# A change to a kernel

A Trainium2 kernel in raw Bass. Each change is traced through the code before it is run; then its result is given, and at the end why.

## The inputs

From the reference program:

~~~python
D_MODEL = 1024
BATCH = 1
SEQ = 512
DEPTH = 1
HEAD_DIM = 64
A_HEADS = 8
A_WIDTH = A_HEADS * HEAD_DIM
DECAY_LORA = 64
ICLR_LORA = 64
GATE_LORA = 160
GN_EPS = 64e-5
B_HEADS = 8
B_WIDTH = B_HEADS * HEAD_DIM
MOBA_BLOCK = 256
MOBA_TOP_K = 3
MOBA_Q_CHUNK = 16
FFN_HIDDEN = ((8 * D_MODEL // 3 + 255) // 256) * 256
RMS_EPS = 1e-6
SHIFT_WIDTH = 3 * A_WIDTH + DECAY_LORA + ICLR_LORA + GATE_LORA
PROJ_WIDTH = SHIFT_WIDTH + 3 * B_WIDTH + 2 * D_MODEL
kernel_name = "hybrid_rwkv7_moba_gated_block"
_drawn_inputs = setup_inputs
def setup_inputs(seed: int = 0) -> dict:
    key = jax.random.key(seed)
    ks = jax.random.split(key, 22)
    L = DEPTH
    f32 = jnp.float32
    def nrm(k, shape, scale):
        return jax.random.normal(k, shape, f32) * scale
    return {
        "x": nrm(ks[0], (BATCH, SEQ, D_MODEL), 1.0),
        "norm_mix_g": 1.0 + nrm(ks[1], (L, D_MODEL), 0.02),
        "w_in": nrm(ks[2], (L, D_MODEL, PROJ_WIDTH), D_MODEL ** -0.5),
        "mu_shift": jax.random.uniform(ks[3], (L, SHIFT_WIDTH), f32),
        "w0": jax.random.uniform(ks[4], (L, A_WIDTH), f32, -6.0, 0.0),
        "w_decay_up": nrm(ks[5], (L, DECAY_LORA, A_WIDTH), 0.5 * DECAY_LORA ** -0.5),
        "a0": nrm(ks[6], (L, A_WIDTH), 0.5),
        "w_iclr_up": nrm(ks[7], (L, ICLR_LORA, A_WIDTH), ICLR_LORA ** -0.5),
        "w_gate_up": nrm(ks[8], (L, GATE_LORA, A_WIDTH), GATE_LORA ** -0.5),
        "k_k": 0.85 + nrm(ks[9], (L, A_WIDTH), 0.05),
        "k_a": 1.0 + nrm(ks[10], (L, A_WIDTH), 0.05),
        "r_k": nrm(ks[11], (L, A_HEADS, HEAD_DIM), 0.1),
        "ln_x_w": 1.0 + nrm(ks[12], (L, A_WIDTH), 0.02),
        "ln_x_b": nrm(ks[13], (L, A_WIDTH), 0.02),
        "w_up_a": nrm(ks[14], (L, A_WIDTH, D_MODEL), A_WIDTH ** -0.5),
        "w_up_b": nrm(ks[15], (L, B_WIDTH, D_MODEL), B_WIDTH ** -0.5),
        "w_o": nrm(ks[16], (L, D_MODEL, D_MODEL), D_MODEL ** -0.5),
        "norm_ffn_g": 1.0 + nrm(ks[17], (L, D_MODEL), 0.02),
        "w_ffn_in": nrm(ks[18], (L, D_MODEL, 2 * FFN_HIDDEN), D_MODEL ** -0.5),
        "w_ffn_out": nrm(ks[19], (L, FFN_HIDDEN, D_MODEL), FFN_HIDDEN ** -0.5),
        "norm_final_g": 1.0 + nrm(ks[20], (D_MODEL,), 0.02),
    }
def setup_inputs(seed=0):
    import zlib
    import numpy as np
    out = dict(_drawn_inputs(seed))
    spreads = {}
    factors = {'norm_mix_g': 3.801,
     'w_decay_up': 7.212,
     'k_k': 27.079,
     'k_a': 3.041,
     'ln_x_w': 61.998,
     'ln_x_b': 59.278,
     'norm_ffn_g': 11.659,
     'norm_final_g': 8.763}
    for name, (base, spread) in spreads.items():
        noise = np.random.default_rng([zlib.crc32(name.encode()), seed]).standard_normal(out[name].shape)
        drawn = base * np.exp(spread * noise) if base else spread * noise
        out[name] = __import__('jax').numpy.asarray(drawn.astype(out[name].dtype))
    for name, factor in factors.items():
        out[name] = (out[name] * factor).astype(out[name].dtype)
    return out
~~~

## The kernel

This version passes the check below. Parts that the changes do not touch are left out, as marked.

~~~python
from contextlib import ExitStack
import concourse.bass as bass
from concourse import mybir
F32 = mybir.dt.float32
F32R = mybir.dt.float32r
U32 = mybir.dt.uint32
ALU = mybir.AluOpType
ACT = mybir.ActivationFunctionType
AX = mybir.AxisListType
P = 128
D = 1024
T = 512
KD = D // P
TT = T // P
HD = 64
AW = 512
NP_ = AW // P
NH = AW // HD
GL = 160
GH = GL // 2
# ... lines 21 to 28 left out
C_WD, C_GD = 1536, 1664
C_Q = 1824
# ... lines 31 to 38 stand in the diff
U_WO = 51
# ... lines 40 to 45 stand in the diff
_at = 0
for _n, _k in (("mu", 12), ("mu_wa", 1), ("mu_g", 2), ("w0", 4), ("a0", 4), ("k_k", 4), ("k_a", 4),
               ("r_k", 4), ("ln_w", 4), ("ln_b", 4), ("g_mix", 8), ("g_ffn", 8)):
    PC[_n] = (_at, _k)
    _at += _k
NPAR = _at
def build(nc, x, norm_mix_g, w_in, mu_shift, w0, w_decay_up, a0, w_iclr_up, w_gate_up, k_k, k_a, r_k,
# ... lines 53 to 55 left out
    w_in, w_up_a, w_up_b, w_o = w_in[0], w_up_a[0], w_up_b[0], w_o[0]
    w_ffn_in, w_ffn_out = w_ffn_in[0], w_ffn_out[0]
    with ExitStack() as ctx:
        at = [(nc.sbuf_base + 31) // 32 * 32]
        top = [0]
        def sb(name, shape, dt=F32):
            t = nc.alloc_sbuf_tensor_at(name, shape, dt, offset=at[0])
            n = 4
            for s in shape[1:]:
                n *= s
            at[0] += (n + 31) // 32 * 32
            top[0] = max(top[0], at[0])
            assert at[0] <= nc.sbuf_usable_end, (name, at[0])
            return t
        def sem(name):
            return ctx.enter_context(nc.semaphore(name))
        PS = ctx.enter_context(nc.psum_tensor("PS", [P, 8, 512], F32))
        ident = sb("ident", [P, P])
        blk1 = sb("blk1", [P, P])
        par = sb("par", [P, NPAR])
        omka = sb("omka", [P, 4])
        hT_hi = sb("hT_hi", [P, KD, T], F32R)
        hT_lo = sb("hT_lo", [P, KD, T], F32R)
        wraw = sb("wraw", [P, NRAW, 1024])
        w_hi = sb("w_hi", [P, NSPL, 1024], F32R)
        w_lo = sb("w_lo", [P, NSPL, 1024], F32R)
        ss = sb("ss", [P, 3, TT])
        rstd = sb("rstd", [P, 3, TT])
        base = at[0]
# ... lines 85 to 90 stand in the diff
        prow = sb("prow", [P, P])
        tmpi = sb("tmpi", [P, P])
        at[0] = mixers
        rkvT = sb("rkvT", [P, 12, T])
        wupda = sb("wupda", [P, AW])
        wupg = sb("wupg", [GH, 2, AW])
        loraT = sb("loraT", [P, T])
        gdT = sb("gdT", [GH, 2, T])
        m_st = sb("m_st", [P, P])
        m_si = sb("m_si", [P, 2, P])
# ... lines 101 to 111 stand in the diff
        V_tok = sb("V_tok", [P, AW])
        B_tok = sb("B_tok", [P, AW])
# ... lines 114 to 146 left out
        at[0] = mixers
# ... lines 148 to 150 left out
        V_b = sb("V_b", [P, TT, AW])
# ... lines 152 to 163 left out
        at[0] = mixed
# ... lines 165 to 169 left out
        at[0] = base
# ... lines 171 to 176 left out
        at[0] = base
        xn2 = sb("xn2", [P, TT, D])
        junk2 = sb("junk2", [P, D])
        at[0] = base
# ... lines 181 to 185 left out
        w_loaded = [sem(f"w_loaded{i}") for i in range(NRAW)]
        w_hi_ready = sem("w_hi_ready")
        w_lo_ready = sem("w_lo_ready")
        w_used = sem("w_used")
# ... lines 190 to 204 left out
        hlo_ready = sem("hlo_ready")
        raw_ready = sem("raw_ready")
        rawd_ready = sem("rawd_ready")
        mixed_ready = sem("mixed_ready")
        lora_ready = sem("lora_ready")
        zeros_ready = sem("zeros_ready")
# ... lines 211 to 214 left out
        nrm2_ready = sem("nrm2_ready")
# ... lines 216 to 219 left out
        sg_ready = sem("sg_ready")
        a_ready = sem("a_ready")
# ... lines 222 to 246 left out
        bonv_ready = sem("bonv_ready")
        gate_mm = sem("gate_mm")
        gate_ready = sem("gate_ready")
# ... lines 250 to 257 left out
        yT_ready = sem("yT_ready")
# ... lines 259 to 261 left out
        vb_ready = sem("vb_ready")
# ... lines 263 to 286 left out
        prod_ready = sem("prod_ready")
# ... lines 288 to 295 left out
        def pc(name, i=0, n=None):
            o, k = PC[name]
            return par[:, o + i:o + i + (k if n is None else n)]
        def wide(col, n=P):
            return col.unsqueeze(2).to_broadcast([P, col.shape[1], n])
        def first(t, b):
# ... lines 302 to 307 stand in the diff
        @block.sync
        def _(sp):
            def start_unit(u, fourth):
                slot = fourth % NRAW
                if not isinstance(u, int) or u >= NRAW:
                    sp.wait_ge(w_lo_ready, u - NRAW + 1)
                return slot
            def load_cols(u, fourth, w, c0, n=P, k0=0):
                slot = start_unit(u, fourth)
                dst = wraw[:, slot, 0:8 * n].rearrange("p (k c) -> p k c", k=8)
                src = w.rearrange("(k p) c -> p k c", p=P)
                for h in range(2):
                    sp.dma_start(dst[:, 4 * h:4 * h + 4, :], src[:, 4 * h:4 * h + 4, bass.ds(c0, n)])\
                      .then_inc(w_loaded[slot], 16)
            def load_rows(u, fourth, w, r0):
                slot = start_unit(u, fourth)
                for h in range(2):
                    sp.dma_start(wraw[:, slot, 512 * h:512 * h + 512],
# ... lines 326 to 343 stand in the diff
                for h in range(2):
                    sp.dma_start(wraw[:, slot, 512 * h:512 * h + 512],
                                 w_in[(2 * j + h) * P:(2 * j + h + 1) * P, C_VB:C_VB + AW])\
                      .then_inc(w_loaded[slot], 16)
            sp.wait_ge(yalo_ready, TT)
            for t in range(TT):
                sp.dma_start(x2[:, t, :], xd[:, t, :]).then_inc(x_again, 16)
            for p in range(NP_):
                load_cols(U_QK + 2 * p, U_QK + 2 * p, w_in, C_Q + P * p)
                load_cols(U_QK + 2 * p + 1, U_QK + 2 * p + 1, w_in, C_KB + P * p)
            with sp.Fori(1, 3) as i1:
                for m in range(4):
                    u = U_GU - 12 + 12 * i1 + 3 * m
                    f = U_GU + 3 * m
                    load_cols(u, f, w_in, C_GA - 4 * P + (4 * i1 + m) * P)
                    load_cols(u + 1, f + 1, w_in, C_GB - 4 * P + (4 * i1 + m) * P)
                    slot = start_unit(u + 2, f + 2)
                    dst = wraw[:, slot, :].rearrange("p (k c) -> p k c", k=8)
# ... lines 362 to 378 left out
            sp.wait_ge(w_used, N_UNITS)
            sp.dma_start(gfin[:], norm_final_g.partition_broadcast(P)).then_inc(gfin_loaded, 16)
            for t in range(TT):
                sp.wait_ge(fin_ready, t + 1)
                sp.dma_start(outd[:, t, :], fin[:, t % 2, :]).then_inc(out_done[t % 2], 16)
            for i in range(2):
                sp.wait_ge(out_done[i], 16 * TT // 2)
        @block.gpsimd
        def _(pool):
# ... lines 388 to 394 left out
            rows = ((mu_shift[0, 0:1536], "mu", P), (mu_shift[0, C_WD:C_WD + P], "mu_wa", P),
                    (mu_shift[0, C_GD:C_GD + GL], "mu_g", GH), (w0[0], "w0", P), (a0[0], "a0", P),
                    (k_k[0], "k_k", P), (k_a[0], "k_a", P), (r_k[0].rearrange("h d -> (h d)"), "r_k", P),
                    (ln_x_w[0], "ln_w", P), (ln_x_b[0], "ln_b", P), (norm_mix_g[0], "g_mix", P),
                    (norm_ffn_g[0], "g_ffn", P))
            for src, name, wdt in rows:
                o, k = PC[name]
                pool.dma_start(prow[o:o + k, 0:wdt], src.rearrange("(r c) -> r c", c=wdt)).then_inc(par_loaded, 16)
            link(pool.memset(tmpi[:], 1.0))
            link(pool.affine_select(out=ident[:], in_=tmpi[:], compare_op=ALU.is_equal, fill=0.0, base=0,
                                    pattern=[[-1, P]], channel_multiplier=1))
            link(pool.memset(blk1[:], 0.0))
# ... lines 407 to 415 stand in the diff
            link(pool.memset(m_si[:], 1.0))
            for i in range(2):
                link(pool.affine_select(out=m_si[:, i, :], in_=m_si[:, i, :], compare_op=ALU.is_ge, fill=0.0,
                                        base=i - 1, pattern=[[1, P]], channel_multiplier=-1))
# ... lines 420 to 422 left out
            for li, b in enumerate([1] + LEVELS[:-1]):
# ... lines 424 to 426 left out
                link(pool.affine_select(out=f, in_=f, compare_op=ALU.is_ge, fill=0.0, base=-b,
                                        pattern=[[-2 * b, nq], [0, b]], channel_multiplier=1))
                link(pool.affine_select(out=f, in_=f, compare_op=ALU.is_ge, fill=0.0, base=2 * b - 1,
                                        pattern=[[2 * b, nq], [0, b]], channel_multiplier=-1))
                link(pool.memset(v[:, :, 1, :], 0.0))
                link(pool.affine_select(out=lmask[:, li, :], in_=lmask[:, li, :], compare_op=ALU.not_equal, fill=1.0,
                                        base=0, pattern=[[-1, P]], channel_multiplier=1))
            for fill, base_ in ((-1.0, 0), (1.0, -1)):
                if fill < 0:
# ... lines 436 to 443 stand in the diff
            pool.memset(MT_rb[:, :, 1, :], 0.0)
            pool.memset(LK_rk[:], 0.0).then_inc(zeros_ready, 1)
            def keys(c):
# ... lines 447 to 452 stand in the diff
                par_ = c % 2
                cs = slice(c * P, (c + 1) * P)
                r_c, k_c = rkvT[:, 0:4, cs], rkvT[:, 4:8, cs]
                pool.wait_ge(a_ready, c + 1)
                link(pool.tensor_tensor(kp[:], aT[:], wide(pc("k_a")), ALU.mult))
# ... lines 458 to 460 left out
                link(pool.tensor_tensor(X[:], X[:], wide(x63[:]), ALU.subtract))
                pool.tensor_tensor(sg[:], X[:], sg[:], ALU.subtract).then_inc(P_ready, 1)
# ... lines 463 to 469 left out
                pool.tensor_tensor(Bt[:], Bt[:], En[:], ALU.mult)
# ... lines 471 to 476 stand in the diff
                    pool.wait_ge(bonus_mm, c)
# ... lines 478 to 484 left out
                pool.tensor_tensor(rk[:], rk[:], wide(pc("r_k")), ALU.mult).then_inc(rk_ready, 1)
# ... lines 486 to 503 left out
            def after_y3(c):
                pool.wait_ge(yT_ready, c + 1)
                pool.wait_ge(bonv_ready, c + 1)
                link(pool.tensor_tensor(yT[:], yT[:], bonv[:], ALU.add))
                pool.wait_ge(gate_ready, c + 1)
# ... lines 509 to 528 left out
            link(pool.affine_select(out=dist[:], in_=sc[:, 0, :], compare_op=ALU.is_ge, fill=BIG, base=T - P,
                                    pattern=[[-1, T]], channel_multiplier=1))
# ... lines 531 to 536 left out
            with pool.Fori(0, KD // 2) as i:
# ... lines 538 to 542 left out
        def _(act):
            def split_hi(u, fourth):
                s = fourth % NRAW
                act.wait_ge(w_loaded[s], (u - fourth % NRAW) // NRAW * 32 + 32 if isinstance(u, int)
# ... lines 547 to 553 stand in the diff
                    act.wait_ge(ss_ready, which * TT + t)
                act.activation(junk_[:], src[:, t, :], ACT.Square, accum_out=ss[:, which, t:t + 1])\
                   .then_inc(ss_ready, 1)
            def std(k):
                act.wait_ge(ms_ready, k + 1)
                act.activation(rstd[:, k // TT, k % TT:k % TT + 1], ss[:, k // TT, k % TT:k % TT + 1], ACT.Sqrt)\
# ... lines 560 to 564 left out
            split_hi(0, 0)
            split_hi(1, 1)
            def h_hi(which, name):
                for k in range(KD):
                    act.wait_ge(xT_ready, which * KD + k + 1)
                    if which == 0 and k == 0:
                        act.wait_ge(par_ready, 1)
# ... lines 572 to 597 stand in the diff
                    ins = act.activation(sg[:, p, :], cols(2, "p (a b) -> p a b", b=P)[:, p, :], ACT.Sigmoid,
                                         bias=pc("w0", p, 1))
                ins.then_inc(sg_ready, 1)
                act.wait_ge(za_mm, c + 1)
                if c:
                    act.wait_ge(B_K_ready, c)
                for p in range(NP_):
                    ins = act.activation(aT[:, p, :], cols(3, "p (a b) -> p a b", b=P)[:, p, :], ACT.Sigmoid,
                                         bias=pc("a0", p, 1))
                ins.then_inc(a_ready, 1)
            def exps(c):
                act.wait_ge(X_ready, c + 1)
                if c > 1:
                    act.wait_ge(gg_ready, c - 1)
                act.activation(gmid[:], x63[:], ACT.Exp, scale=-CDEC).then_inc(gmid_ready, 1)
                act.wait_ge(P_ready, c + 1)
                if c:
                    act.wait_ge(kkE_R_ready, c)
                    act.wait_ge(rk_ready, c)
                act.activation(Ep[:], X[:], ACT.Exp, scale=-CDEC)
                act.activation(En[:], X[:], ACT.Exp, scale=CDEC)
                act.activation(Ee[:], sg[:], ACT.Exp, scale=-CDEC).then_inc(E_ready, 1)
            def norms(c):
                act.wait_ge(nrm2_ready, c + 1)
                act.activation(rinv[:], rinv[:], ACT.Sqrt).then_inc(nrm_ready, 1)
            def tokens(c):
                for i, (dst, bank) in enumerate(((V_tok, 2), (B_tok, 3), (K_tok, 0))):
# ... lines 625 to 628 left out
                    act.activation(dst[:], PS[:, bank, :], ACT.Copy).then_inc(tok_ready, 1)
            def merge(c, li, half):
# ... lines 631 to 635 left out
                if li < 5:
                    act.activation(first(Tm[:, hs, :], b), z[:, 0], ACT.Copy)
                    act.activation(second(TmT[:, hs, :], b), z[:, 1], ACT.Copy).then_inc(T_ready, 1)
                else:
                    act.activation(TmT[0:HD, hs, HD:P], PS[0:HD, 6 + half, 0:256].rearrange("p (h d) -> p h d", d=HD),
                                   ACT.Copy).then_inc(T_ready, 1)
            def minus_u(c):
                for half in range(2):
# ... lines 644 to 647 left out
                    act.activation(U_sb[:, 4 * half:4 * half + 4, :],
                                   PS[:, 6 + half, 0:256].rearrange("p (h d) -> p h d", d=HD), ACT.Copy,
                                   scale=-1.0).then_inc(U_ready, 1)
            def gate_out(c):
# ... lines 652 to 654 left out
                act.activation(gsb[:].rearrange("p a b -> p (a b)"), PS[:, 3, :], ACT.Copy).then_inc(gate_ready, 1)
# ... lines 656 to 658 left out
            def y_affine(c):
# ... lines 660 to 662 left out
                for p in range(NP_):
                    ins = act.activation(yT[:, p, :], cols(1, "p (a b) -> p a b", b=P)[:, p, :], ACT.Identity,
                                         bias=pc("ln_b", p, 1), scale=pc("ln_w", p, 1))
                ins.then_inc(yT_ready, 1)
# ... lines 667 to 675 stand in the diff
                if c:
# ... lines 677 to 679 left out
                if more:
                    sigmoids(c + 1)
                merge(c, 1, 0)
                merge(c, 1, 1)
                if more:
                    norms(c + 1)
# ... lines 686 to 691 left out
                if more:
                    exps(c + 1)
                for li in range(4, 6):
                    merge(c, li, 0)
                    merge(c, li, 1)
# ... lines 697 to 710 stand in the diff
                    split_hi(u + 2, u + 2)
                    act.wait_ge(w_used, u + 1)
                    if p >= 2:
                        act.wait_ge(s_done, 8 * (p - 1))
                    act.activation(dst[:, p % 2, :], PS[:, i, :], ACT.Copy, scale=scale).then_inc(qk_ready, 1)
# ... lines 716 to 730 left out
            def ob_hi(p):
                act.wait_ge(obf_ready, p + 1)
                act.activation(obT_hi[:, p, :], obf[:], ACT.Copy).then_inc(obhi_ready, 1)
# ... lines 734 to 746 left out
            with act.Fori(0, 2) as i:
                for m in range(4):
# ... lines 749 to 751 left out
                    for g in range(2):
                        split_hi(u + 2 + g, f + 2 + g)
                        act.wait_ge(w_used, u + g + 1)
# ... lines 755 to 766 left out
            with act.Fori(0, FT // 2) as i:
                for j in range(2):
# ... lines 769 to 771 left out
                    act.wait_ge(w_used, u + 1)
                    act.activation(sgf[:, j, :], PS[:, 2 * j, :], ACT.Sigmoid).then_inc(sgf_ready, 1)
                    split_hi(u + 3, f + 3)
                    act.wait_ge(prod_ready, 2 * i + j + 3)
                    act.activation(act_hi[:, bass.ds(2 * i + j, 1), :], prod[:, j:j + 1, :], ACT.Copy)\
                       .then_inc(acthi_ready, 1)
            with act.Fori(0, (FT - 2) // 4) as i:
                for j in range(4):
                    split_hi(U_FO + 2 + 4 * i + j, U_FO + 2 + j)
            act.wait_ge(w_used, N_UNITS)
            for m in range(1, KD, 2):
                act.activation(zT[:, m, :], PS[:, m, :], ACT.Copy).then_inc(zT_ready, 1)
# ... lines 784 to 787 left out
        def _(dve):
# ... lines 789 to 792 left out
                dve.wait_ge(dve_order, n[0])
# ... lines 794 to 800 stand in the diff
                dve.wait_ge(ss_ready, k + 1)
                s = ss[:, which, t:t + 1]
                dve.tensor_scalar(s, s, 1.0 / D, RMS_EPS, ALU.mult, ALU.add).then_inc(ms_ready, 1)
            def norm(src, dst, which, t):
# ... lines 805 to 809 left out
                if dst is not None:
                    dve.tensor_scalar(dst[:, t, :], src[:, t, :], r, None, ALU.mult).then_inc(xn_ready, 1)
            def h_lo(which, name):
                for k in range(KD):
                    dve.wait_ge(hhi_ready, which * KD + k + 1)
                    dve.scalar_tensor_tensor(out=hT_lo[:, k, :], in0=PS[:, k, :], scalar=pc(name, k, 1),
                                             in1=hT_hi[:, k, :].bitcast(F32), op0=ALU.mult, op1=ALU.subtract)\
                       .then_inc(hlo_ready, 1)
            dve.wait_ge(par_T, 1)
            dve.tensor_copy(par[:], PS[:, 7, 0:NPAR]).then_inc(par_ready, 1)
            dve.wait_ge(par_ready, 1)
            dve.tensor_scalar(omka[:], pc("k_a"), -1.0, 1.0, ALU.mult, ALU.add).then_inc(omka_ready, 1)
            for t in range(TT):
# ... lines 823 to 853 stand in the diff
                   .then_inc(nrm2_ready, 1)
            def key_norm2(c):
                dve.wait_ge(nrm_ready, c + 1)
                dve.reciprocal(rinv[:], rinv[:]).then_inc(rinv_ready, 1)
            def decay_sums(c):
                dve.wait_ge(sg_ready, c + 1)
                if c:
                    dve.wait_ge(E_ready, c)
                link(dve.tensor_tensor_scan(X[:].rearrange("p a b -> p (a b)"), resets[:],
                                            sg[:].rearrange("p a b -> p (a b)"), 0.0, ALU.mult, ALU.add))
                if c:
                    dve.wait_ge(gmid_ready, c)
                dve.tensor_copy(x63[:], X[:, :, HD - 1]).then_inc(X_ready, 1)
            def scores(c):
                for q in range(10):
# ... lines 869 to 872 left out
                    if q < 2:
                        dst = M_ts[:, 4 * odd:4 * odd + 4, :]
                        mask = m_st[:].unsqueeze(1).to_broadcast([P, 4, P])
                        src = cols(q % 4, "p (h t) -> p h t", h=4)
                    else:
                        h = 4 * odd + 2 * ((q - 2) % 4 // 2)
                        dst = (MT_rb if q < 6 else LK_rk)[:, h:h + 2]
                        mask = m_si[:].unsqueeze(1).to_broadcast([P, 2, 2, P])
                        src = cols(q % 4, "p (h k t) -> p h k t", h=2, k=2)
                    dve.copy_predicated(out=dst, mask=mask.bitcast(U32), data=src).then_inc(score_ready, 1)
# ... lines 883 to 908 left out
            def bonus(c):
# ... lines 910 to 912 left out
                dve.tensor_tensor(bonv[:], cols(2, "p (a b) -> p a b", b=P), rkvT[:, 8:12, c * P:(c + 1) * P],
                                  ALU.mult).then_inc(bonv_ready, 1)
# ... lines 915 to 942 left out
            def ya_lo(c):
                cs = slice(c * P, (c + 1) * P)
# ... lines 945 to 954 stand in the diff
                first_merge(c)
# ... lines 956 to 959 left out
                if more:
                    key_norm(c + 1)
                    decay_sums(c + 1)
                merge(c, 2, 0)
                merge(c, 2, 1)
                if more:
                    key_norm2(c + 1)
# ... lines 967 to 976 left out
                    state(c)
# ... lines 978 to 985 stand in the diff
                    u = U_QK + 2 * p + i
                    split_lo(u + 2, u + 2)
            def score_bias(h, t):
# ... lines 989 to 994 left out
                dve.tensor_tensor_reduce(sc[:, k % 2, 0:w], PS[:, 2 + k % 2, 0:w], alibi[:, h % 2, T - w:T],
# ... lines 996 to 1029 left out
            dve.memset(ss[:, 0, 0:1], 0.0).then_inc(gmul_ready, 2)
            with dve.Fori(0, 2) as i:
                for m in range(4):
# ... lines 1033 to 1036 left out
                    for g in range(3):
                        split_lo(u + 2 + g, f + 2 + g)
                    dve.wait_ge(sgate_ready, 2 * k + 2)
                    dve.wait_ge(w_used, u + 3)
# ... lines 1041 to 1043 left out
                    dve.tensor_tensor(mixT_lo[:, bass.ds(k, 1), :], msum[:, m % 2:m % 2 + 1, :],
                                      mixT_hi[:, bass.ds(k, 1), :].bitcast(F32), ALU.subtract)\
# ... lines 1046 to 1051 stand in the diff
                dve.tensor_tensor(x2[:, t, :].rearrange("p (a b) -> p a b", a=2),
                                  x2[:, t, :].rearrange("p (a b) -> p a b", a=2), PS[:, 2 * t:2 * t + 2, :],
                                  ALU.add).then_inc(x2_ready, 1)
            for t in range(TT):
# ... lines 1056 to 1062 stand in the diff
                    f = U_FI + 2 * j
                    k = 2 * i + j
                    split_lo(u + 2, f + 2)
                    dve.wait_ge(sgf_ready, k + 1)
                    dve.tensor_tensor(gact[:, j, :], sgf[:, j, :], PS[:, 2 * j, :], ALU.mult).then_inc(gact_ready, 1)
                    split_lo(u + 3, f + 3)
                    dve.wait_ge(gact_ready, k + 1)
                    dve.wait_ge(w_used, u + 2)
                    dve.tensor_tensor(prod[:, j, :], gact[:, j, :], PS[:, 2 * j + 1, :], ALU.mult)\
                       .then_inc(prod_ready, 1)
                    dve.wait_ge(acthi_ready, k + 1)
                    dve.tensor_tensor(act_lo[:, bass.ds(k, 1), :], prod[:, j:j + 1, :],
                                      act_hi[:, bass.ds(k, 1), :].bitcast(F32), ALU.subtract)\
                       .then_inc(actlo_ready, 1)
            with dve.Fori(0, (FT - 2) // 4) as i:
                for j in range(4):
                    split_lo(U_FO + 2 + 4 * i + j, U_FO + 2 + j)
            dve.wait_ge(w_used, N_UNITS)
# ... lines 1081 to 1096 left out
        def _(pe):
            def three(out_, a_hi, a_lo, b_hi, b_lo, start, stop):
                pe.matmul(out_, a_hi, b_hi, start=start, stop=False)
                pe.matmul(out_, a_hi, b_lo, start=False, stop=False)
                return pe.matmul(out_, a_lo, b_hi, start=False, stop=stop)
            def project(u, fourth, bank, width=P, act_=(hT_hi, hT_lo), k0=0, nk=KD, fresh=None):
                q = fourth % NSPL
                for k in range(nk):
                    if fresh is not None:
                        pe.wait_ge(hlo_ready, fresh + k + 1)
                    w = slice((k0 + k) * width, (k0 + k + 1) * width)
                    ins = three(PS[0:width, bank, :], w_hi[:, q, w], w_lo[:, q, w], act_[0][:, k, :],
                                act_[1][:, k, :], k == 0, k == nk - 1)
                return ins
            def take(u):
                pe.wait_ge(w_lo_ready, u + 1)
            def transposes(which, src):
                for t in range(TT):
                    pe.wait_ge(xn_ready, which * TT + t + 1)
                    for k in range(KD):
# ... lines 1117 to 1119 left out
            pe.wait_ge(consts, 1)
            pe.wait_ge(par_loaded, 16 * 12)
# ... lines 1122 to 1141 stand in the diff
                    pe.wait_ge(tok_ready, 3 * c)
                else:
                    pe.wait_ge(lora_ready, 2)
                    pe.wait_ge(lora_w_loaded, 48)
                for p in range(NP_):
                    ins = pe.matmul(PS[:, 2, p * P:(p + 1) * P], wupda[0:HD, p * P:(p + 1) * P], loraT[0:HD, cs],
                                    start=True, stop=True)
                ins.then_inc(z_mm, 1)
                for p in range(NP_):
                    ins = pe.matmul(PS[:, 3, p * P:(p + 1) * P], wupda[HD:P, p * P:(p + 1) * P], loraT[HD:P, cs],
                                    start=True, stop=True)
# ... lines 1153 to 1160 stand in the diff
                par_ = c % 2
                pe.wait_ge(B_K_ready, c + 1)
                pe.wait_ge(kkE_R_ready, c + 1)
                def bank_free(q):
                    if q >= 4:
                        pe.wait_ge(score_ready, 10 * c + q - 3)
# ... lines 1167 to 1173 stand in the diff
                    for i in range(4 if q < 2 else 2):
                        for odd in range(2):
# ... lines 1176 to 1232 left out
            def solve(c):
# ... lines 1234 to 1250 left out
                pe.wait_ge(sg_ready, min(c + 2, TT))
                pe.matmul(PS[:, 2, :], blk1[:], rk[:].rearrange("p a b -> p (a b)"), start=True, stop=True)\
                  .then_inc(bonus_mm, 1)
                pe.wait_ge(a_ready, min(c + 2, TT))
# ... lines 1255 to 1267 left out
            def state(c):
                pe.wait_ge(U_ready, 2 * c + 2)
                if c + 1 < TT:
                    pe.wait_ge(nrm2_ready, c + 2)
# ... lines 1272 to 1278 left out
            def outputs(c):
                par_ = c % 2
                if c:
                    pe.wait_ge(yT_ready, c)
# ... lines 1283 to 1294 left out
            def y_T(c):
                pe.wait_ge(yn_ready, c + 1)
                if c + 1 < TT:
                    pe.wait_ge(score_ready, 10 * (c + 1) + 10)
                for p in range(NP_):
# ... lines 1300 to 1307 stand in the diff
                scores(c)
                tokens(c)
                if c:
                    y_T(c - 1)
                for li in range(6):
# ... lines 1313 to 1316 left out
                    if more and li == 0:
                        lora(c + 1)
                    if more and li == 1:
                        key_norm(c + 1)
# ... lines 1321 to 1331 stand in the diff
                for kk_ in range(2):
                    k = 2 * j + kk_
# ... lines 1334 to 1340 stand in the diff
                for i in range(2):
                    u = U_QK + 2 * p + i
# ... lines 1343 to 1350 stand in the diff
                r = slice(HD * (h % 2), HD * (h % 2) + HD)
                if t == 0:
                    pe.wait_ge(qk_ready, 2 * (h // 2) + 2)
                if k >= 2:
# ... lines 1355 to 1360 stand in the diff
                t = k % TT
# ... lines 1362 to 1367 left out
            def values(k):
# ... lines 1369 to 1372 left out
                for j in range(t + 1):
                    ins = pe.matmul(PS[:, 6, t * HD:(t + 1) * HD], PT[:, k % 2, j, :],
                                    V_b[:, j, h * HD:(h + 1) * HD], start=j == 0, stop=j == t)
# ... lines 1376 to 1400 left out
            with pe.Fori(0, 2) as i:
                for m in range(4):
# ... lines 1403 to 1406 left out
                    for g in range(2):
# ... lines 1408 to 1410 left out
                        project(u + g, f + g, b + g).then_inc(w_used, 1)
# ... lines 1412 to 1414 left out
                    ins.then_inc(w_used, 1)
            def by_rows(u, fourth, k, start, stop):
                q = fourth % NSPL
                take(u)
                for t in range(TT):
                    ts = slice(t * P, (t + 1) * P)
# ... lines 1421 to 1424 left out
                ins.then_inc(w_used, 1)
            pe.wait_ge(mixlo_ready, KD)
# ... lines 1427 to 1430 left out
            with pe.Fori(0, FT // 2) as i:
                for j in range(2):
                    k = 2 * i + j
                    for g in range(2):
# ... lines 1435 to 1437 left out
                        if g == 0:
                            pe.wait_ge(prod_ready, k + 1)
                        project(u, f, 2 * j + g, fresh=KD if j == g == 0 else None).then_inc(w_used, 1)
            def down(u, fourth, k, start, stop):
# ... lines 1442 to 1448 left out
                ins.then_inc(w_used, 1)
# ... lines 1450 to 1455 left out
            pe.wait_ge(zT_ready, KD)
# ... lines 1457 to 1478 left out
~~~

## The check

Each version is built for the chip and then run in the instruction-level simulator with its race detector on. The run must end, and the outputs must be finite and agree with the reference within bounds. A version can fail by a data race, a semaphore race, a deadlock, NaN or inf, wrong values, a read of memory that it has not written, or a refusal by the build. The simulator fills memory that was never written with NaN and refuses most reads of bytes that still belong to an earlier tile. The race detector takes semaphore waits and drains, with what follows from them, as order. Queue order serves between TensorE's matmuls and transposes, except in the row-tile case below; on another engine it does not order a compute instruction's write after an earlier compute instruction's read, whatever the distance. It also counts as data races, when nothing orders them, two engines on one PSUM bank and 32-partition quadrant, reads included; two matmuls from different row tiles of one tiling mode into one bank and quadrant; and two Pool instructions in which different Q7 cores both read or both write the same 16 partitions, the cores being counted from each operand's start partition. A wait on an engine's compute instruction covers its earlier compute instructions. Most reads of SBUF or PSUM bytes last written under another tensor's name are refused, padding included.

## Change 1, to the kernel above

~~~diff
--- before.py
+++ after.py
@@ -31,8 +31,8 @@
 C_KB, C_VB = C_Q + 512, C_Q + 1024
 C_GA = C_Q + 1536
 C_GB = C_GA + D
-U_RKV = 0
-U_LORA = 12
+U_LORA = 0
+U_RKV = 3
 U_VB = 15
 U_QK = 19
 U_GU = 27
@@ -40,6 +40,9 @@
 U_FI = 59
 U_FO = 103
 N_UNITS = U_FO + FT
+N_SHIFT = 15
+RKV_TILE = [4, 5, 6, 7, 0, 1, 2, 3, 8, 9, 10, 11]
+VB_BANK = [0, 5, 6, 7]
 NRAW = 4
 NSPL = 2
 PC = {}
@@ -85,6 +88,12 @@
         yaT_hi = sb("yaT_hi", [P, NP_, T], F32R)
         yaT_lo = sb("yaT_lo", [P, NP_, T], F32R)
         mixers = at[0]
+        at[0] = base
+        raw = sb("raw", [P, 2, 516])
+        rawd = sb("rawd", [P, 2, 512])
+        lmix = sb("lmix", [P, 3, 512])
+        assert at[0] <= mixers
+        at[0] = mixers
         xt = sb("xt", [P, TT, D])
         xn = sb("xn", [P, TT, D])
         junk = sb("junk", [P, D])
@@ -101,11 +110,6 @@
         lmask = sb("lmask", [P, 6, P])
         umask = sb("umask", [P, HD])
         resets = sb("resets", [P, 4 * P])
-        chunk0 = at[0]
-        raw = sb("raw", [P, 2, 516])
-        rawd = sb("rawd", [P, 2, 512])
-        lmix = sb("lmix", [P, 3, 512])
-        at[0] = chunk0
         kkE_R = sb("kkE_R", [P, 2, NP_, 2, P])
         Bt = sb("Bt", [P, NP_, P])
         Kt = sb("Kt", [P, NP_, P])
@@ -302,6 +306,10 @@
             return t.rearrange("p h (q two r) -> p h q two r", two=2, r=b)[:, :, :, 0, :]
         def second(t, b):
             return t.rearrange("p h (q two r) -> p h q two r", two=2, r=b)[:, :, :, 1, :]
+        def unit_width(u):
+            return KD * GH if isinstance(u, int) and u in (U_LORA + 1, U_LORA + 2) else 1024
+        def shift_bank(u):
+            return 4 + u % 2 if u else 0
         def cols(bank, shape, **k):
             return PS[:, bank, :].rearrange(shape, **k)
         block = ctx.enter_context(nc.Block())
@@ -326,18 +334,16 @@
                                  w[bass.ds(r0, P), 512 * h:512 * h + 512]).then_inc(w_loaded[slot], 16)
             for t in range(TT):
                 sp.dma_start(xt[:, t, :], xd[:, t, :]).then_inc(x_loaded[t], 16)
-            for j in range(NRAW):
-                load_cols(U_RKV + j, U_RKV + j, w_in, P * j)
+            load_cols(U_LORA, U_LORA, w_in, C_WD)
+            for h in range(2):
+                load_cols(U_LORA + 1 + h, U_LORA + 1 + h, w_in, C_GD + GH * h, n=GH)
+            load_cols(U_RKV, U_RKV, w_in, RKV_TILE[0] * P)
             sp.wait_ge(xT_ready, KD)
             sp.dma_start(wupda[0:HD, :], w_decay_up[0]).then_inc(lora_w_loaded, 16)
             sp.dma_start(wupda[HD:P, :], w_iclr_up[0]).then_inc(lora_w_loaded, 16)
             sp.dma_start(wupg[:], w_gate_up[0].rearrange("(h p) c -> p h c", p=GH)).then_inc(lora_w_loaded, 16)
-            with sp.Fori(1, 3) as i:
-                for j in range(4):
-                    load_cols(U_RKV + 4 * i + j, j, w_in, (4 * i + j) * P)
-            load_cols(U_LORA, U_LORA, w_in, C_WD)
-            for h in range(2):
-                load_cols(U_LORA + 1 + h, U_LORA + 1 + h, w_in, C_GD + GH * h, n=GH)
+            for j in range(1, 12):
+                load_cols(U_RKV + j, U_RKV + j, w_in, RKV_TILE[j] * P)
             for j in range(4):
                 u = U_VB + j
                 slot = start_unit(u, u)
@@ -407,9 +413,9 @@
             pool.memset(blk1[0:HD, 0:HD], 1.0)
             link(pool.memset(blk1[HD:P, HD:P], 1.0))
             pool.memset(ss[:, 2, :], 0.0).then_inc(consts, 1)
+            pool.memset(raw[:, :, 0:1], 0.0).then_inc(zeros_ready, 1)
             pool.wait_ge(xT_ready, KD)
             pool.wait_ge(par_ready, 1)
-            pool.memset(raw[:, :, 0:1], 0.0).then_inc(zeros_ready, 1)
             link(pool.memset(m_st[:], 1.0))
             link(pool.affine_select(out=m_st[:], in_=m_st[:], compare_op=ALU.is_ge, fill=0.0, base=-1,
                                     pattern=[[-1, P]], channel_multiplier=1))
@@ -436,8 +442,6 @@
                     link(pool.memset(umask[:], 0.0))
                 link(pool.affine_select(out=umask[:], in_=umask[:], compare_op=ALU.not_equal, fill=fill, base=base_,
                                         pattern=[[-2, HD]], channel_multiplier=1))
-            pool.wait_ge(mixed_ready, 15)
-            pool.wait_ge(lora_ready, 2)
             for h in range(NH):
                 pool.tensor_copy(M_ts[:, h, :], ident[:])
                 pool.tensor_copy(MT_rb[:, h, 0, :], ident[:])
@@ -447,6 +451,8 @@
                 kc = rkvT[:, 4:8, c * P:(c + 1) * P]
                 if c:
                     pool.wait_ge(nrm2_mm, c)
+                else:
+                    pool.wait_ge(mixed_ready, U_RKV + 4)
                 link(pool.tensor_tensor(kk[:], kc, wide(pc("k_k")), ALU.mult))
                 pool.tensor_tensor(sq[:], kk[:], kk[:], ALU.mult).then_inc(kkf_sq, 1)
             def factors(c):
@@ -471,6 +477,8 @@
                 pool.tensor_tensor(Kt[:], kp[:], En[:], ALU.mult).then_inc(B_K_ready, 1)
                 if c >= 2:
                     pool.wait_ge(y_mm, c - 1)
+                if c == 0:
+                    pool.wait_ge(mixed_ready, U_RKV + 8)
                 pool.tensor_tensor(kkE_R[:, par_, :, 0, :], kk[:], Ee[:], ALU.mult)
                 pool.tensor_tensor(kkE_R[:, par_, :, 1, :], r_c, Ep[:], ALU.mult).then_inc(kkE_R_ready, 1)
                 if c:
@@ -547,7 +555,8 @@
                             else (u - s) * (32 // NRAW) + 32)
                 if not isinstance(u, int) or u >= NSPL:
                     act.wait_ge(w_used, u - NSPL + 1)
-                act.activation(w_hi[:, fourth % NSPL, :], wraw[:, s, :], ACT.Copy).then_inc(w_hi_ready, 1)
+                n = unit_width(u)
+                act.activation(w_hi[:, fourth % NSPL, 0:n], wraw[:, s, 0:n], ACT.Copy).then_inc(w_hi_ready, 1)
             def squares(src, junk_, which, t, ready):
                 act.wait_ge(*ready)
                 if which or t:
@@ -572,26 +581,16 @@
                     act.activation(hT_hi[:, k, :], PS[:, k, :], ACT.Copy, scale=pc(name, k, 1))\
                        .then_inc(hhi_ready, 1)
             h_hi(0, "g_mix")
-            def raw_tile(u, j):
-                act.wait_ge(w_used, U_RKV + u + 1)
-                if not isinstance(u, int) or u >= 2:
+            def raw_tile(u):
+                act.wait_ge(w_used, u + 1)
+                if u >= 2:
                     act.wait_ge(mixed_ready, u - 1)
-                act.activation(raw[:, j, 1:T + 1], PS[:, j, :], ACT.Copy).then_inc(raw_ready, 1)
-            act.wait_ge(zeros_ready, 1)
-            for j in range(4):
-                split_hi(j + 2, j + 2)
-                raw_tile(j, j % 2)
-            with act.Fori(1, 3) as i:
-                for j in range(4):
-                    split_hi(4 * i + j + 2, j + 2)
-                    raw_tile(4 * i + j, j % 2)
-            for j in range(12, 15):
-                split_hi(j + 2, j + 2)
-                raw_tile(j, j % 2)
-            act.wait_ge(mixed_ready, 15)
-            act.activation(loraT[0:HD, :], lmix[0:HD, 0, :], ACT.Tanh)
-            act.activation(loraT[HD:P, :], lmix[HD:P, 0, :], ACT.Copy).then_inc(lora_ready, 1)
-            act.activation(gdT[:], lmix[0:GH, 1:3, :], ACT.Sigmoid).then_inc(lora_ready, 1)
+                act.activation(raw[:, u % 2, 1:T + 1], PS[:, shift_bank(u), :], ACT.Copy).then_inc(raw_ready, 1)
+            def lora_inputs():
+                act.wait_ge(mixed_ready, U_LORA + 3)
+                act.activation(loraT[0:HD, :], lmix[0:HD, 0, :], ACT.Tanh)
+                act.activation(loraT[HD:P, :], lmix[HD:P, 0, :], ACT.Copy).then_inc(lora_ready, 1)
+                act.activation(gdT[:], lmix[0:GH, 1:3, :], ACT.Sigmoid).then_inc(lora_ready, 1)
             def sigmoids(c):
                 act.wait_ge(z_mm, c + 1)
                 for p in range(NP_):
@@ -667,9 +666,17 @@
             def ya_hi(c):
                 act.wait_ge(ya_ready, c + 1)
                 act.activation(yaT_hi[:, :, c * P:(c + 1) * P], yT[:], ACT.Copy).then_inc(yahi_ready, 1)
-            sigmoids(0)
-            norms(0)
-            exps(0)
+            for u in range(N_SHIFT):
+                split_hi(u + 2, u + 2)
+                raw_tile(u)
+                if u == 3:
+                    lora_inputs()
+                if u == 5:
+                    sigmoids(0)
+                if u == 9:
+                    norms(0)
+                if u == 11:
+                    exps(0)
             for c in range(TT):
                 more = c + 1 < TT
                 tokens(c)
@@ -697,14 +704,16 @@
                 gate_out(c)
                 minus_u(c)
                 ystd(c)
+            split_hi(U_VB + 2, U_VB + 2)
             y_affine(TT - 1)
+            split_hi(U_VB + 3, U_VB + 3)
             ya_hi(TT - 1)
+            for j in range(2, 4):
+                split_hi(U_VB + j + 2, U_VB + j + 2)
             act.wait_ge(yalo_ready, TT)
-            for j in range(4):
-                split_hi(U_VB + j + 2, U_VB + j + 2)
             act.wait_ge(w_used, U_VB + 4)
             for t in range(TT):
-                act.activation(V_b[:, t, :], PS[:, t, :], ACT.Copy).then_inc(vb_ready, 1)
+                act.activation(V_b[:, t, :], PS[:, VB_BANK[t], :], ACT.Copy).then_inc(vb_ready, 1)
             def q_k(p):
                 for i, (dst, scale) in enumerate(((qT, -HD ** -0.5), (kT, 1.0))):
                     u = U_QK + 2 * p + i
@@ -794,7 +803,8 @@
             def split_lo(u, fourth):
                 s, q = fourth % NRAW, fourth % NSPL
                 dve.wait_ge(w_hi_ready, u + 1)
-                dve.tensor_tensor(w_lo[:, q, :], wraw[:, s, :], w_hi[:, q, :].bitcast(F32), ALU.subtract)\
+                n = unit_width(u)
+                dve.tensor_tensor(w_lo[:, q, 0:n], wraw[:, s, 0:n], w_hi[:, q, 0:n].bitcast(F32), ALU.subtract)\
                    .then_inc(w_lo_ready, 1)
             def mean_square(which, t):
                 k = which * TT + t
@@ -823,31 +833,25 @@
                 mean_square(0, t)
             for t in range(TT):
                 norm(xt, xn, 0, t)
-            h_lo(0, "g_mix")
             split_lo(0, 0)
             split_lo(1, 1)
-            def shift(u, j, dst, mu, np_=P):
+            h_lo(0, "g_mix")
+            def shift(u):
+                np_, j = P, u % 2
+                if u == U_LORA:
+                    dst, mu = lmix[:, 0, :], pc("mu_wa")
+                elif u < U_RKV:
+                    np_ = GH
+                    dst, mu = lmix[0:GH, u, :], par[0:GH, PC["mu_g"][0] + u - 1:PC["mu_g"][0] + u]
+                else:
+                    tile = RKV_TILE[u - U_RKV]
+                    dst, mu = rkvT[:, tile, :], pc("mu", tile, 1)
                 dve.wait_ge(raw_ready, u + 1)
                 dve.tensor_tensor(rawd[0:np_, j, :], raw[0:np_, j, 0:T], raw[0:np_, j, 1:T + 1], ALU.subtract)\
                    .then_inc(rawd_ready, 1)
                 dve.wait_ge(rawd_ready, u + 1)
                 dve.scalar_tensor_tensor(out=dst, in0=rawd[0:np_, j, :], scalar=mu, in1=raw[0:np_, j, 1:T + 1],
                                          op0=ALU.mult, op1=ALU.add).then_inc(mixed_ready, 1)
-            for j in range(4):
-                split_lo(j + 2, j + 2)
-                shift(j, j % 2, rkvT[:, j, :], pc("mu", j, 1))
-            with dve.Fori(1, 3) as i:
-                for j in range(4):
-                    split_lo(4 * i + j + 2, j + 2)
-                    shift(4 * i + j, j % 2, rkvT[:, bass.ds(4 * i + j, 1), :].rearrange("p a b -> p (a b)"),
-                          par[:, bass.ds(4 * i + j, 1)])
-            for j in range(12, 15):
-                split_lo(j + 2, j + 2)
-                if j == 12:
-                    shift(j, j % 2, lmix[:, 0, :], pc("mu_wa"))
-                else:
-                    shift(j, j % 2, lmix[0:GH, j - 12, :], par[0:GH, PC["mu_g"][0] + j - 13:PC["mu_g"][0] + j - 12],
-                          GH)
             def key_norm(c):
                 dve.wait_ge(nrm2_mm, c + 1)
                 dve.tensor_scalar(rinv[:], cols(0, "p (a b) -> p a b", b=P), 1e-24, None, ALU.max)\
@@ -945,10 +949,17 @@
                 dve.wait_ge(yahi_ready, c + 1)
                 dve.tensor_tensor(yaT_lo[:, :, cs], yT[:], yaT_hi[:, :, cs].bitcast(F32), ALU.subtract)\
                    .then_inc(yalo_ready, 1)
-            dve.wait_ge(lora_ready, 2)
-            key_norm(0)
-            key_norm2(0)
-            decay_sums(0)
+            dve.wait_ge(zeros_ready, 1)
+            for u in range(N_SHIFT):
+                split_lo(u + 2, u + 2)
+                shift(u)
+                if u == 6:
+                    dve.wait_ge(zeros_ready, 2)
+                    decay_sums(0)
+                if u == 9:
+                    key_norm(0)
+                if u == 10:
+                    key_norm2(0)
             for c in range(TT):
                 more = c + 1 < TT
                 scores(c)
@@ -978,8 +989,10 @@
                 y_centre(c)
                 y_var(c)
                 y_rstd(c)
+            split_lo(U_VB + 2, U_VB + 2)
+            split_lo(U_VB + 3, U_VB + 3)
             ya_lo(TT - 1)
-            for j in range(4):
+            for j in range(2, 4):
                 split_lo(U_VB + j + 2, U_VB + j + 2)
             def q_k_split(p):
                 for i in range(2):
@@ -1046,6 +1059,7 @@
                        .then_inc(mixlo_ready, 1)
             for k in range(KD):
                 split_lo(U_WO + k + 2, U_WO + k + 2)
+            dve.memset(ss[:, 0, 0:1], 0.0).then_inc(prod_ready, 2)
             dve.wait_ge(x_again, 16 * TT)
             dve.wait_ge(w_used, U_WO + KD)
             for t in range(TT):
@@ -1056,7 +1070,6 @@
                 mean_square(1, t)
                 norm(x2, xn2, 1, t)
             h_lo(1, "g_ffn")
-            dve.memset(ss[:, 0, 0:1], 0.0).then_inc(prod_ready, 2)
             with dve.Fori(0, FT // 2) as i:
                 for j in range(2):
                     u = U_FI + 4 * i + 2 * j
@@ -1122,20 +1135,6 @@
             pe.transpose(PS[:, 7, 0:NPAR], prow[0:NPAR, :], ident[0:NPAR, 0:NPAR]).then_inc(par_T, 1)
             pe.wait_ge(par_ready, 1)
             transposes(0, xn)
-            def shift_tile(u, fourth, width=P):
-                take(u)
-                if not isinstance(u, int) or u >= 2:
-                    pe.wait_ge(raw_ready, u - 1)
-                project(u, fourth, fourth % 2, width, fresh=0 if fourth == 0 and isinstance(u, int) else None)\
-                    .then_inc(w_used, 1)
-            for j in range(4):
-                shift_tile(j, j)
-            with pe.Fori(1, 3) as i:
-                for j in range(4):
-                    shift_tile(4 * i + j, j)
-            shift_tile(12, 12)
-            shift_tile(13, 13, GH)
-            shift_tile(14, 14, GH)
             def lora(c):
                 cs = slice(c * P, (c + 1) * P)
                 if c:
@@ -1153,8 +1152,6 @@
                 ins.then_inc(za_mm, 1)
             def key_norm(c):
                 pe.wait_ge(kkf_sq, c + 1)
-                if c == 0:
-                    pe.wait_ge(raw_ready, 15)
                 pe.matmul(PS[:, 0, :], blk1[:], sq[:].rearrange("p a b -> p (a b)"), start=True, stop=True)\
                   .then_inc(nrm2_mm, 1)
             def scores(c):
@@ -1167,7 +1164,7 @@
                     elif c:
                         pe.wait_ge(*((S_ready, c), (yc_ready, c), (bonv_ready, c), (gate_ready, c))[q])
                     else:
-                        pe.wait_ge(*((nrm2_ready, 1), (raw_ready, 15), (sg_ready, 1), (a_ready, 1))[q])
+                        pe.wait_ge(*((nrm2_ready, 1), (hlo_ready, KD), (sg_ready, 1), (a_ready, 1))[q])
                 for q in range(0, 10, 2):
                     bank_free(q)
                     bank_free(q + 1)
@@ -1300,8 +1297,18 @@
                     ins = pe.transpose(PS[:, 1, p * P:(p + 1) * P],
                                        yT[:, p, :], ident[:])
                 ins.then_inc(yT_mm, 1)
-            lora(0)
-            key_norm(0)
+            for u in range(N_SHIFT):
+                take(u)
+                if u >= 3:
+                    pe.wait_ge(raw_ready, u - 1)
+                project(u, u, shift_bank(u), GH if u in (U_LORA + 1, U_LORA + 2) else P, fresh=0 if u == 0 else None)\
+                    .then_inc(w_used, 1)
+                if u == 4:
+                    lora(0)
+                if u == 8:
+                    key_norm(0)
+            pe.wait_ge(raw_ready, N_SHIFT)
+            pe.wait_ge(mixed_ready, N_SHIFT)
             pe.wait_ge(zeros_ready, 2)
             for c in range(TT):
                 more = c + 1 < TT
@@ -1321,11 +1328,9 @@
                 solve(c)
                 state(c) if more else None
                 outputs(c)
-            y_T(TT - 1)
-            pe.wait_ge(bonv_ready, TT)
-            pe.wait_ge(gate_ready, TT)
-            pe.wait_ge(yT_ready, TT)
             for j in range(4):
+                if j == 1:
+                    y_T(TT - 1)
                 u = U_VB + j
                 q = u % NSPL
                 take(u)
@@ -1334,7 +1339,7 @@
                     w = slice(512 * kk_, 512 * kk_ + 512)
                     for t in range(TT):
                         ts = slice(t * P, (t + 1) * P)
-                        ins = three(PS[:, t, :], hT_hi[:, k, ts], hT_lo[:, k, ts], w_hi[:, q, w], w_lo[:, q, w],
+                        ins = three(PS[:, VB_BANK[t], :], hT_hi[:, k, ts], hT_lo[:, k, ts], w_hi[:, q, w], w_lo[:, q, w],
                                     k == 0, k == KD - 1)
                 ins.then_inc(w_used, 1)
             def q_k(p):
@@ -1343,8 +1348,10 @@
                     take(u)
                     if p:
                         pe.wait_ge(qk_ready, 2 * (p - 1) + i + 1)
+                    elif i:
+                        pe.wait_ge(yT_ready, TT)
                     else:
-                        pe.wait_ge(vb_ready, i + 1)
+                        pe.wait_ge(vb_ready, 1)
                     project(u, u, i).then_inc(w_used, 1)
             def attn_scores(k):
                 h, t = k // TT, k % TT
@@ -1355,6 +1362,8 @@
                     pe.wait_ge(sc_ready, k - 1)
                 else:
                     pe.wait_ge(vb_ready, TT)
+                    pe.wait_ge(bonv_ready, TT)
+                    pe.wait_ge(gate_ready, TT)
                 pe.matmul(PS[:, 2 + k % 2, 0:P * (t + 1)], qT[r, (h // 2) % 2, t * P:(t + 1) * P],
                           kT[r, (h // 2) % 2, 0:P * (t + 1)], start=True, stop=True).then_inc(s_done, 1)
             def probs_T(k):
~~~

### Trace

**Step 1. The hunks, in order.**
- Constants: `U_LORA = 0`, `U_RKV = 3`, `N_SHIFT = 15`, a tile permutation `RKV_TILE`, and `VB_BANK = [0, 5, 6, 7]`.
- `raw`, `rawd`, `lmix` move from `chunk0` to `base`, over `yaT_hi`/`yaT_lo`.
- New helpers `unit_width` and `shift_bank`. SP loads the lora units first.
- Pool: the `raw` zero column moves earlier. The waits on `mixed_ready` 15 and `lora_ready` 2 go. Waits for 7 and 11 arrive.
- ACT and DVE: narrow splits, unrolled shift loop, chunk-0 work threaded in, and an early split of units 17 and 18.
- DVE: the `prod_ready` memset moves up.
- PE: shift tiles use banks 0/4/5, `lora(0)` follows unit 4, `key_norm(0)` follows unit 8, `y_T(3)` sits inside the V_b loop, and bank waits change.

**Step 2. Overlay size.** `raw` is 2·516·4 = 4128, `rawd` 4096, `lmix` 6144: 14368 bytes. `yaT_hi` plus `yaT_lo` is 16384, so the assert holds. Are the old readers finished when `ya_hi(0)` writes? PE waits `mixed_ready` 15 before `scores(0)`, and `ya_hi(0)` depends on those results. ACT's own read of `lmix` precedes `yahi_ready`, on which `ya_lo` waits. Each `yaT` slice is written before it is read. Closed by `pe.wait_ge(mixed_ready, N_SHIFT)`.

**Step 3. Other overlays.** From `mixers`: xt 0–16384, xn to 32768, junk to 36864, prow and tmpi to 37888. rkvT takes 0–24576, wupda and wupg reach 30720, loraT 32768, gdT 36864. The first rkvT write, `shift(3)`, waits `raw_ready` 4, which follows `w_used`, and so all PE transposes and the DVE norms before them. loraT and gdT wait `mixed_ready` 3, with the same history. kkE_R, Bt and Kt no longer share bytes with `raw`, `rawd` or `lmix`, so the removed Pool waits guard no overlay printed. The list of tiles at lines 114–146 is left out.

**Step 4. Narrow units.** Units 1 and 2 load 8·80 = 640 columns into slots never filled before. `unit_width` gives 640 to both splits, and PE's last slice is 560:640. No unwritten column is read. `raw_tile(1)` reads all 128 partitions of bank 5 while the matmul writes 80. The rest holds the finite transposes of xn, and `shift` uses only `0:GH`.

**Step 5. Loads and semaphores.** Unit 4 waits `w_lo_ready` 1 and goes to slot 0; ACT waits `w_loaded[0]` at 64. Unit 14 waits 11; unit 15 waits 12. Each load adds 32, so the counts agree. Unit 3 loads column tile 4 and `shift(3)` writes tile 4 with mu 4; unit 7 is tile 0; unit 14 is tile 11. mu_g for units 1 and 2 is column 0 and 1, as before.

**Step 6. Shift banks.** Unit 0 writes bank 0 with `fresh=0`: its first matmul waits `hlo_ready` 1 and its last 8. Unit 1 is bank 5, unit 2 bank 4, both after `hlo_ready` 8. Unit 3 (bank 5) waits `raw_ready` 2; unit 4 (bank 4) waits 3; unit 14 (bank 4) waits 13, which is `raw_tile(12)`. `lora(0)` takes banks 2 and 3, whose last readers are under `hlo_ready` 8. `key_norm(0)` takes bank 0 after `raw_ready` 7, past `raw_tile(0)`.

**Step 7. `raw` and `rawd` reuse.** ACT waits `mixed_ready` u−1 from u = 2, so `shift(u-2)` is complete. DVE's `rawd` rewrite waits `raw_ready` u+1, which carries the same order. The zero column is read only after `dve.wait_ge(zeros_ready, 1)`. ACT writes 1:513, disjoint from it, so dropping ACT's wait is harmless.

**Step 8. Can the threaded work lock?**
- ACT u=3 waits `mixed_ready` 3; `shift(2)` needs `w_hi_ready` 5 and `raw_ready` 3, both issued.
- PE's `lora(0)` after unit 4 needs `lora_ready` 2. ACT reaches it with `w_used` 4.
- ACT u=5 needs `w_used` 6, then `z_mm` 1: PE gets there after lora.
- DVE u=6 waits `zeros_ready` 2; Pool's path to it waits only `xT_ready` and `par_ready`.
- Pool `keys(0)` waits 7, met by `shift(6)`. PE's `key_norm(0)` follows unit 8, DVE's follows `shift(9)`, and ACT's `norms(0)` follows `raw_tile(9)`.
- ACT u=11 waits `P_ready` 1. Pool needs `a_ready` and `X_ready`; even a hidden `rinv_ready` wait is served by DVE at u=10, using `raw_ready` 11.

No cycle appears.

**Step 9. Partial rkvT.** `keys(0)` reads tiles 4–7, which are units 3–6, and `mixed_ready` 7 is exact. `r_c` reads tiles 0–3, units 7–10, and 11 is exact. V tiles are used after PE's wait for 15. `resets` is read by `decay_sums(0)` after `zeros_ready` 2, which covers Pool's earlier writes.

**Step 10. `scores(0)`.** Bank 0 waits `nrm2_ready` 1; bank 1 waits `hlo_ready` 8, its last reader; banks 2 and 3 wait the sigmoids. Banks 4 and 5 are covered by `raw_ready` 15.

**Step 11. Tail order.** PE unit 15 needs `w_lo_ready` 16, reached inside the shift loop. ACT `split_hi(17)` waits `w_used` 16; `y_affine(3)` waits for `y_T(3)`, which PE issues before unit 16. `split_hi(18)` waits 17. `ya_hi(3)` precedes `split_hi(19)`, whose load waits `yalo_ready` 4. DVE runs 17, 18, `ya_lo(3)`, then 19. This order is acyclic, and all of 17–20 are split once.

**Step 12. Tail banks.** Are 0, 5, 6, 7 free at unit 15? Bank 0 was last read by `tokens(3)` on ACT as far as is printed. `outputs(3)` consumes `U_sb`, made by ACT after `tokens(3)`; its wait line is left out. Banks 6 and 7 are read by `minus_u` before `U_ready`. Bank 5 sits in the solve, whose copies feed later PE work; the lines are left out. Banks 1, 2, 3, still being read by y, bonus and gate, are avoided.

`q_k(0)` takes bank 0 after `vb_ready` 1 and bank 1 after `yT_ready` 4. `attn_scores(0)` waits `vb_ready` 4, `bonv_ready` 4 and `gate_ready` 4 before banks 2 and 3, and thus before later use of 5–7.

**Step 13. V_b bytes.** ACT still waits `yalo_ready` 4 and `w_used` 19, covering DVE's bonus and PE's `y_T(3)`; `ya_ready` covers Pool.

**Step 14. `prod_ready`.** The +2 now comes before `h_lo(1)`. Could PE overwrite bank 0 early? `fresh=KD` waits `hlo_ready` 9 first and 16 before bank 1. ACT waits for at least 3. The written `ss[:, 0, 0:1]` has no later printed reader.

**Step 15. Weighing.** No printed line yields a fault. The riskiest new access is unit 15 writing banks 0, 5, 6 and 7 without a wait of its own, closed by the `U_ready` history from `then_inc(U_ready, 1)`, though part of that path is unprinted. A PSUM race there would be the first alternative. The forecast is a pass.

Verdict before the run: it passes the check (chance of passing: 82 in 100).

### Result

The version passed the check.

## Why change 1 passed

A near version read memory that it had not written, or went out of bounds:

~~~text
RuntimeError: Attempt to read data for sbuf tensor wraw_55 (id: 12) accessed memory that's partially uninitialized
~~~

From that version to this one:

~~~diff
--- before.py
+++ after.py
@@ -43,5 +43,5 @@
 N_SHIFT = 15
 RKV_TILE = [4, 5, 6, 7, 0, 1, 2, 3, 8, 9, 10, 11]
-VB_BANK = [2, 5, 6, 7]
+VB_BANK = [0, 5, 6, 7]
 NRAW = 4
 NSPL = 2
@@ -307,4 +307,6 @@
         def second(t, b):
             return t.rearrange("p h (q two r) -> p h q two r", two=2, r=b)[:, :, :, 1, :]
+        def unit_width(u):
+            return KD * GH if isinstance(u, int) and u in (U_LORA + 1, U_LORA + 2) else 1024
         def shift_bank(u):
             return 4 + u % 2 if u else 0
@@ -554,5 +556,6 @@
                 if not isinstance(u, int) or u >= NSPL:
                     act.wait_ge(w_used, u - NSPL + 1)
-                act.activation(w_hi[:, fourth % NSPL, :], wraw[:, s, :], ACT.Copy).then_inc(w_hi_ready, 1)
+                n = unit_width(u)
+                act.activation(w_hi[:, fourth % NSPL, 0:n], wraw[:, s, 0:n], ACT.Copy).then_inc(w_hi_ready, 1)
             def squares(src, junk_, which, t, ready):
                 act.wait_ge(*ready)
@@ -801,5 +804,6 @@
                 s, q = fourth % NRAW, fourth % NSPL
                 dve.wait_ge(w_hi_ready, u + 1)
-                dve.tensor_tensor(w_lo[:, q, :], wraw[:, s, :], w_hi[:, q, :].bitcast(F32), ALU.subtract)\
+                n = unit_width(u)
+                dve.tensor_tensor(w_lo[:, q, 0:n], wraw[:, s, 0:n], w_hi[:, q, 0:n].bitcast(F32), ALU.subtract)\
                    .then_inc(w_lo_ready, 1)
             def mean_square(which, t):
@@ -946,8 +950,10 @@
                 dve.tensor_tensor(yaT_lo[:, :, cs], yT[:], yaT_hi[:, :, cs].bitcast(F32), ALU.subtract)\
                    .then_inc(yalo_ready, 1)
+            dve.wait_ge(zeros_ready, 1)
             for u in range(N_SHIFT):
                 split_lo(u + 2, u + 2)
                 shift(u)
                 if u == 6:
+                    dve.wait_ge(zeros_ready, 2)
                     decay_sums(0)
                 if u == 9:
@@ -1323,5 +1329,4 @@
                 state(c) if more else None
                 outputs(c)
-            pe.wait_ge(bonv_ready, TT)
             for j in range(4):
                 if j == 1:
@@ -1346,4 +1351,6 @@
                     elif i:
                         pe.wait_ge(yT_ready, TT)
+                    else:
+                        pe.wait_ge(vb_ready, 1)
                     project(u, u, i).then_inc(w_used, 1)
             def attn_scores(k):
@@ -1356,4 +1363,5 @@
                 else:
                     pe.wait_ge(vb_ready, TT)
+                    pe.wait_ge(bonv_ready, TT)
                     pe.wait_ge(gate_ready, TT)
                 pe.matmul(PS[:, 2 + k % 2, 0:P * (t + 1)], qT[r, (h // 2) % 2, t * P:(t + 1) * P],
~~~

The easiest place to break was the reordered narrow load. With `U_LORA = 0`, units 1 and 2 are the first fills of `wraw` slots 1 and 2, and `n=GH` writes 8·80 = 640 of 1024 columns. The rule, from the check and the message, is that most reads of memory never written are refused, the splits' reads of `wraw` among them.

The near version split the full row, `wraw[:, s, :]`, so 384 columns per partition were never written. Its message names that buffer: "sbuf tensor wraw_55 ... partially uninitialized". The instruction is not named; likely it is ACT's `split_hi(1, 1)`, which precedes DVE's read of the same slot.

Here `n = unit_width(u)` gives `KD * GH` = 640 for those two units. Both `wraw[:, s, 0:n]` reads stop there. PE's last slice for width 80 is 560:640, so it needs nothing beyond.

The old kernel also split full rows, but its narrow units were 13 and 14. Units 9 and 10 had already filled slots 1 and 2 with 1024 columns, so the tail was stale yet written, and PE did not use it.

The other lines that differ, such as `VB_BANK` and the added waits, have no separate run.

On a chip. No chip run of this version is shown, and a pass in the simulator leaves that open.

The trace in hindsight. The forecast was right. Step 4 decided it: it saw slots "never filled before", counted 640 columns and closed both the split reads and PE's last slice 560:640. 

Step 12 rested on left-out lines for the last readers of banks 0 and 5. Step 3 left open the tiles at lines 114 to 146, and steps 8 and 13 relied on Pool code that is only partly printed. The pass settles these doubts for the simulator, including the threaded chunk-0 work and the `VB_BANK` writes. It does not show which line would fail if one wait were removed; that is not run.

To carry over. When loads of unequal width are reordered over rotating slots, check whether a narrow load has become a slot's first fill, and whether every reader stops at the columns it wrote.
